# A change to a kernel

A Trainium2 kernel in Tile for eight cores. Each change is traced through the code before it is run; then its result is given, and at the end why.

## The inputs

From the reference program:

~~~python
D_MODEL = 1024
BATCH = 1
SEQ = 512
DEPTH = 1
D_MIX = D_MODEL
D_A = D_MIX // 2
D_B = D_MIX - D_A
HEAD_DIM = 64
H_A = D_A // HEAD_DIM
H_B = D_B // HEAD_DIM
N_KV = 2
GQA = H_B // N_KV
D_KV = N_KV * HEAD_DIM
CHUNK = 128
CMP_BLOCK = 32
CMP_STRIDE = 16
CMP_HIDDEN = 256
SEL_BLOCK = 64
N_SELECT = 16
WINDOW = 512
Q_BLOCK = 128
N_GATES = 3
D_IN = 2 * D_A + D_B + 6 * D_KV + N_GATES * H_B
D_FF = int(math.ceil(8 * D_MODEL / 3 / 256)) * 256
EPS = 1e-6
NEG = -1e30
FORCE = 1e4
kernel_name = "hybrid_gmlp_nsa_parallel_heads"
_first_inputs = setup_float32
_narrow_inputs = setup_float32
~~~

## The kernel

This version passes the check below. Parts that the changes do not touch are left out, as marked.

~~~python
import ml_dtypes
import numpy as np
from concourse import mybir
import concourse.bass as bass
from concourse.libnrt import PhysicalAddress, get_dma_mask_from_physical, logical_to_physical_core_id
BF = mybir.dt.bfloat16
FP = mybir.dt.float16
F32 = mybir.dt.float32
I32 = mybir.dt.int32
ACT = mybir.ActivationFunctionType
ALU = mybir.AluOpType
AX = mybir.AxisListType
ET = mybir.EngineType
NEG = -1e30
EPS = 1e-6
GROUPS = [list(range(8))]
GC = 0.044715
GS = 0.7978845608028654
def input_shard_spec():
    all3 = ("core_a", "core_b", "hbm")
    quad = ("core_b", "hbm")
    return {
        "gmlp_norm_w": (None, all3),
        "gmlp_ws": (None, all3, None, None),
        "gmlp_bs": (None, all3, None),
        "out_norm_a_w": (None, all3),
        "out_norm_b_w": (None, all3),
        "cmp_k_w1": (None, quad, None),
        "cmp_v_w1": (None, quad, None),
        "w_gate": (None, None, all3),
        "w_up": (None, None, all3),
        "w_down": (None, all3, None),
    }
def constants():
    p = np.arange(128)[:, None]
    q = np.arange(128)[None, :]
    table = np.zeros((8, 10), np.float32)
    for r in range(8):
        table[r, r] = 1.0
        table[r, 8 + r // 4] = 1.0
    cb = np.zeros((128, 1150), np.float32)
    cb[:, 0:128] = np.where(q <= p, 0.0, NEG)
    cb[:, 128:256] = np.where(p <= q, 0.0, NEG)
    cb[:, 256:384] = np.where(p <= q, 1.0, 0.0)
    cb[0:64, 384] = 1.0
    cb[64:128, 385] = 1.0
    n = np.arange(31)[None, None, :]
    t = p[:, :, None] + 128 * np.arange(4)[None, :, None]
    cb[:, 386:510] = np.where(16 * n + 31 <= t, 0.0, NEG).reshape(128, 124)
    tt = np.arange(512)[None, :]
    cb[:, 510:1022] = np.where((p < 31) & (16 * p + 31 <= tt), 0.0, NEG)
    cb[:, 1022:1086] = (p % 64 == np.arange(64)[None, :])
    m = np.arange(32)[None, :]
    for b in range(2):
        cb[:, 1086 + 32 * b:1118 + 32 * b] = (m // 16 == b) & (p % 16 == m % 16)
    cf = np.zeros((128, 128), np.float32)
    cf[:, 0:128] = (p % 32 == q % 32)
    bf = ml_dtypes.bfloat16
    return table, cb.astype(bf), cf
def kernel(tc, ins, outs):
    with tc.manual_schedule(engines={ET.PE, ET.Activation, ET.DVE, ET.Pool, ET.SP}):
        body(tc, ins, outs)
def body(tc, ins, outs):
    nc = tc.nc
    out = outs[0]
    pe, ve, sc, gp, sy = nc.tensor, nc.vector, nc.scalar, nc.gpsimd, nc.sync
    table, cb_np, cf_np = constants()
    table_d = nc.inline_tensor(table, name="core_table")
    cb_d = nc.inline_tensor(cb_np, name="const_bf")
    cf_d = nc.inline_tensor(cf_np, name="const_f32")
    sbuf = tc.sbuf_pool(name="sbuf", bufs=1)
    with sbuf as pool:
        def T(shape, dt, name):
            return pool.tile(shape, dt, name=name)
        ident = T([128, 128], BF, "ident")
        gp.memset(ident[:], 0.0)
        gp.affine_select(out=ident[:], in_=ident[:], pattern=[[-1, 128]], compare_op=ALU.not_equal, fill=1.0, base=0, channel_multiplier=1)
        ones = T([128, 128], BF, "ones")
        gp.memset(ones[:], 1.0)
        epst = T([128, 1], F32, "epst")
        ve.memset(epst[:], EPS)
        junk1 = T([128, 1], F32, "junk1")
        def preload(fn):
            sc.activation(junk1[:], epst[:], fn)
        preload(ACT.Sqrt)
        x_sb = T([128, 4, 1024], BF, "x_sb")
        xr = ins["x"][0].rearrange("(b p) c -> p b c", p=128)
        win = ins["w_in"][0].rearrange("(k p) c -> p k c", p=128)
        W = T([128, 8, 8, 64], BF, "W")
        wug = T([128, 8, 67], BF, "wug")
        wgt = T([128, 8, 24], BF, "wgt")
        wgm = T([128, 8, 24], F32, "wgm")
        gbm = T([128, 24], F32, "gbm")
        wgs = T([128, 8, 3], F32, "wgs")
        gb3 = T([128, 3], F32, "gb3")
        gb12 = T([128, 4, 3], F32, "gb12")
        nrow = T([8, 128], BF, "nrow")
        w1 = T([128, 8, 256], BF, "w1")
        crow = T([128, 128], BF, "crow")
        gp.memset(crow[:], 0.0)
        cb = T([128, 1150], BF, "cb")
        wz = T([128, 512], BF, "wz")
        ve.memset(wz[:], 0.0)
        sy.dma_start(out=nrow[:], in_=ins["norm_mix_w"][0].rearrange("(k p) -> k p", p=128))
        for b in range(4):
            sy.dma_start(out=x_sb[:, b], in_=xr[:, b])
        pid = sy.partition_id()
        grp = pid // 4
        jq = pid % 4
        vpid = ve.partition_id()
        vj = vpid % 4
        def load_kv(slot, i):
            c0 = 1536 + 128 * i
            sy.dma_start(out=W[:, :, slot, :], in_=win[:, :, c0:c0 + 128].rearrange("p k (g c) -> p k g c", g=2)[
                :, :, bass.ds(grp, 1), :].rearrange("p k g c -> p k (g c)"))
        def load_head(t, c0):
            sy.dma_start(out=t, in_=win[:, :, c0:c0 + 512].rearrange("p k (g c) -> p k g c", g=8)[
                :, :, bass.ds(pid, 1), :].rearrange("p k g c -> p k (g c)"))
        load_kv(4, 0)
        load_kv(5, 1)
        sy.dma_start(out=crow[32:40, 0:64], in_=ins["cmp_pos_k"][0, bass.ds(jq * 8, 8), :])
        sy.dma_start(out=crow[32:40, 64:128], in_=ins["cmp_pos_v"][0, bass.ds(jq * 8, 8), :])
        load_kv(0, 2)
        load_kv(1, 4)
        load_head(W[:, :, 2, :], 1024)
        load_head(W[:, :, 3, :], 512)
        for i, nm in enumerate(("cmp_k_w1", "cmp_v_w1")):
            sy.dma_start(out=w1[i * 64:(i + 1) * 64], in_=ins[nm][0].rearrange("(q d) h -> d q h", d=64))
        load_kv(6, 3)
        load_kv(7, 5)
        sy.dma_start(out=cb[:, 0:384], in_=cb_d[:, 0:384])
        oh = T([128, 10], F32, "oh")
        sy.dma_start(out=oh[:], in_=table_d[bass.ds(pid, 1), :].partition_broadcast(128).rearrange("p o c -> p (o c)"))
        load_head(wug[:, :, 0:64], 0)
        sy.dma_start(out=wgt[:], in_=win[:, :, 2304:2328])
        sy.dma_start(out=cb[:, 384:1150], in_=cb_d[:, 384:1150])
        wo = T([128, 8, 1024], BF, "wo")
        xown = T([128, 512], BF, "xown")
        wg = T([128, 8, 352], BF, "wg")
        wu = T([128, 8, 352], BF, "wu")
        wd = T([128, 3, 1024], BF, "wd")
        def load_wo(q, half):
            return sy.dma_start(out=wo[half * 64:(half + 1) * 64, 2 * q:2 * q + 2, :],
                                in_=ins["w_o"][0, half * 512 + q * 128: half * 512 + (q + 1) * 128, :].rearrange("(r p) c -> p r c", p=64))
        def behind(load, trigger):
            tc.add_manual_dep(load.ins, trigger.ins.name, mybir.DependencyInfo(mybir.DependencyClass.Sync, mybir.DependencyReason.DATA), reason="bulk loads behind the exchange")
        def load_rest(part, trigger):
            if part == 0:
                behind(load_wo(0, 0), trigger)
                for n in range(1, 7):
                    load_wo(n // 2, n % 2)
            elif part == 1:
                behind(load_wo(3, 1), trigger)
                for h in range(2):
                    sy.dma_start(out=xown[h * 64:(h + 1) * 64, :], in_=ins["x"][0, bass.ds(pid * 64, 64), h * 512:(h + 1) * 512])
                for (t, nm) in ((wg, "w_gate"), (wu, "w_up")):
                    src = ins[nm][0].rearrange("(k p) c -> p k c", p=128)
                    for q in range(2):
                        sy.dma_start(out=t[:, 4 * q:4 * q + 4, :], in_=src[:, 4 * q:4 * q + 4, :])
            else:
                for m in range(3):
                    rows = 128 if m < 2 else 96
                    d = sy.dma_start(out=wd[0:rows, m, :], in_=ins["w_down"][0, m * 128:m * 128 + rows, :])
                    if m == 0:
                        behind(d, trigger)
        gp.dma_start(out=crow[0:1, 0:64], in_=ins["out_norm_a_w"][0:1, :])
        gp.dma_start(out=crow[0:1, 64:128], in_=ins["out_norm_b_w"][0:1, :])
        gp.dma_start(out=crow[8:16, :], in_=ins["norm_ffn_w"][0].rearrange("(k p) -> k p", p=128))
        gp.dma_start(out=crow[16:17, :], in_=ins["gmlp_bs"][0])
        identh = T([128, 128], FP, "identh")
        gp.tensor_copy(identh[:], ident[:])
        vse = T([128, 4, 2, 65], FP, "vse")
        gp.memset(vse[:].rearrange("p b i c -> p (b i c)"), 1.0)
        Q = T([128, 2, 512], FP, "Q")
        gp.memset(Q[:].rearrange("p i c -> p (i c)"), 0.0)
        w2 = T([128, 2, 2, 64], BF, "w2")
        gp.dma_start(out=w2[:, :, 0, :], in_=ins["cmp_k_w2"][0].rearrange("(f p) d -> p f d", p=128))
        gp.dma_start(out=w2[:, :, 1, :], in_=ins["cmp_v_w2"][0].rearrange("(f p) d -> p f d", p=128))
        ws_sb = T([128, 128], BF, "ws_sb")
        gp.dma_start(out=ws_sb[:], in_=ins["gmlp_ws"][0, 0])
        gb24 = T([128, 24], BF, "gb24")
        gp.dma_start(out=gb24[:], in_=ins["gate_b"][0:1, :].partition_broadcast(128).rearrange("p o c -> p (o c)"))
        nvw = T([128, 64], BF, "nvw")
        gp.dma_start(out=nvw[:], in_=ins["gmlp_norm_w"][0:1, :].partition_broadcast(128).rearrange("p o c -> p (o c)"))
        vce = T([128, 65], FP, "vce")
        gp.memset(vce[:, 0:64], 0.0)
        gp.memset(vce[:, 64:65], 1.0)
        kcT = T([128, 128], FP, "kcT")
        gp.memset(kcT[:], 0.0)
        hid = T([128, 4, 128], FP, "hid")
        gp.memset(hid[:].rearrange("p a n -> p (a n)"), 0.0)
        rowv = T([128, 1], F32, "rowv")
        gp.memset(rowv[:], 0.0)
        gp.affine_select(out=rowv[:], in_=rowv[:], pattern=[[1, 1]], compare_op=ALU.is_ge, fill=NEG, base=-31, channel_multiplier=1)
        cf = T([128, 128], F32, "cf")
        gp.dma_start(out=cf[:], in_=cf_d[:, :])
        cmask, cmaskT, tmask = cb[:, 0:128], cb[:, 128:256], cb[:, 256:384]
        blk2 = cb[:, 384:386]
        cm4 = cb[:, 386:510]
        cm4T = cb[:, 510:1022]
        sel64 = cb[:, 1022:1086]
        selb = cb[:, 1086:1150]
        pair32 = cf[:]
        gident = T([128, 2, 128], FP, "gident")
        fnw = T([128, 256], BF, "fnw")
        ssx = T([128, 4], F32, "ssx")
        sq_junk = T([128, 1024], BF, "sq_junk")
        sq_junk2 = T([128, 1024], BF, "sq_junk2")
        xT = T([128, 8, 512], FP, "xT")
        rsq = T([128, 4], F32, "rsq")
        rstd = T([128, 4], F32, "rstd")
        rstdh = T([128, 4], FP, "rstdh")
        hrstd = T([128, 4], F32, "hrstd")
        rbc = T([128, 512], F32, "rbc")
        nmw32 = T([128, 8], F32, "nmw32")
        qv = T([128, 512], FP, "qv")
        ccol = T([128, 40], F32, "ccol")
# ... lines 218 to 243 left out
        with tc.psum_pool(name="ps1", bufs=1, reuse_waits="tile") as ps1:
            def B(i, shape, dt=F32):
                return ps1.tile(shape, dt, name=f"b{i}")
            tA = [B(0, [128, 4, 256], BF), B(1, [128, 4, 256], BF)]
            tB = [B(6, [128, 4, 256], BF), B(7, [128, 4, 256], BF)]
            def xpose(b):
                t = (tA, tB)[b // 2]
                for k in range(8):
                    pe.transpose(t[k // 4][:, k % 4, (b % 2) * 128:(b % 2) * 128 + 128], x_sb[:, b, k * 128:(k + 1) * 128], ident[:])
            def xcopy(s, ks, e):
                t = (tA, tB)[s]
                for k in ks:
                    o = xT[:, k, s * 256:(s + 1) * 256]
                    if e is ve:
                        ve.tensor_scalar(o, t[k // 4][:, k % 4, :], nmw32[:, k:k + 1], None, ALU.mult)
                    else:
                        sc.activation(o, t[k // 4][:, k % 4, :], ACT.Copy, scale=nmw32[:, k:k + 1])
            def square(b, e):
                if e is ve:
                    ve.tensor_tensor_reduce(sq_junk2[:], x_sb[:, b, :], x_sb[:, b, :], 1.0, 0.0, ALU.mult, ALU.add, ssx[:, b:b + 1])
                else:
                    sc.activation(sq_junk[:], x_sb[:, b, :], ACT.Square, accum_out=ssx[:, b:b + 1])
            def warm(n, tag):
                wt = B(tag, [128, 512])
                for _ in range(n):
                    pe.matmul(wt[:], lhsT=wz[:, 0:128], rhs=wz[:], start=True, stop=True)
            warm(5, 5)
            tn = B(4, [128, 8], BF)
# ... lines 272 to 276 left out
            def pair(k, i):
                return W[:, k, 2 * i:2 * i + 2, :].rearrange("p i c -> p (i c)")
            def feat(dst, i, s, n=256, ks=range(8)):
                for k in ks:
                    pe.matmul(dst[:, s * 256:s * 256 + n], lhsT=pair(k, i), rhs=xT[:, k, s * 256:s * 256 + n],
                              start=k == 0 and s == 0, stop=k == 7, skip_group_check=True)
            xpose(0)
            square(0, sc)
            xpose(1)
            square(1, ve)
            xcopy(0, range(4), ve)
            xcopy(0, range(4, 8), sc)
            xpose(2)
            xpose(3)
            feat(kc, 2, 0)
            xcopy(1, range(4), ve)
            xcopy(1, range(4, 8), sc)
            feat(kc, 2, 1)
            square(2, ve)
            square(3, sc)
            tcn = B(0, [128, 128], BF)
            pe.transpose(tcn[:], crow[:], ident[:])
# ... lines 299 to 330 left out
            with tc.collective(replica_groups=GROUPS, shared_outs=[part_all[:]], sems=1, stream="e0") as cc:
                (recv,) = cc.sems
                inc = cc.remote_dma_broadcast_einops(part_all[:], part[:].rearrange("p a b n -> p (a b n)"), remote_sem=recv, repeat="R p f -> S p R f")
                sent = cc.last_trigger
                cc.wait_inc(recv, inc, acquire=[part_all[:]])
            load_rest(0, sent)
            for g in range(2):
# ... lines 338 to 356 left out
            O = {}
            ofirst = [True, True]
            def scores(tq, between=None):
                n = 128 * (tq + 1)
                ts = slice(tq * 128, n)
                for br in range(2):
                    S = B(br, [128, 512])
                    pe.matmul(S[:, 0:n], lhsT=Q[:, br, ts], rhs=ksw[:, 0:n], start=True, stop=False, skip_group_check=True)
                    pe.matmul(S[:, tq * 128:n], lhsT=ident[:], rhs=cmask, start=False, stop=True, skip_group_check=True)
                    ve.reduce_max(negm[:, tq, br:br + 1], S[:, 0:n], axis=AX.X, negate=True)
                    if between is not None and br == 0:
                        between()
            PT = {}
            def probs(tq):
                n = 128 * (tq + 1)
                ts = slice(tq * 128, n)
                for br in range(2):
                    ST = B(2 + br, [128, 512])
# ... lines 375 to 380 left out
                    P = pool.tile([128, 512], BF, name="PT", bufs=6)
                    PT[tq, br] = P
                    sc.activation(P[:, 0:n], ST[:, 0:n], ACT.Exp)
            def weigh(tq):
                g = tq // 2
                if g not in O:
                    O[g] = B(4 + g, [128, 2, 3, 65])
                for br in range(2):
                    for sb in range(tq + 1):
                        pe.matmul(O[g][:, tq % 2, 1 + br, :], lhsT=PT[tq, br][:, sb * 128:(sb + 1) * 128], rhs=vse[:, sb, br, :],
                                  start=ofirst[g], stop=False, skip_group_check=True)
                        ofirst[g] = False
            def gelu_square(nm):
                xh, sq, inner, g = [t[:].rearrange("p b c -> p (b c)") for t in xg[nm]]
                sc.activation(sq, xh, ACT.Square)
            def gelu_inner(nm):
                xh, sq, inner, g = [t[:].rearrange("p b c -> p (b c)") for t in xg[nm]]
                ve.scalar_tensor_tensor(inner, sq, 1.0 / (4 * GC), xh, ALU.add, ALU.mult)
            def gelu_tanh(nm):
                xh, sq, inner, g = [t[:].rearrange("p b c -> p (b c)") for t in xg[nm]]
                sc.activation(sq, inner, ACT.Tanh, scale=GS * 8 * GC)
            def gelu_out(nm):
                xh, sq, inner, g = [t[:].rearrange("p b c -> p (b c)") for t in xg[nm]]
                ve.scalar_tensor_tensor(g, sq, 1.0, xh, ALU.add, ALU.mult)
# ... lines 405 to 428 left out
            def zug_mm(ks):
                for k in ks:
                    for b in range(4):
                        pe.matmul(zug[:, b, :], lhsT=xT[:, k, b * 128:(b + 1) * 128], rhs=wug[:, k, :], start=k == 0 and b == 0, stop=k == 7, skip_group_check=True)
            zug_mm(range(4))
            pcv = B(7, [128, 96])
            for f in range(2):
                pe.matmul(pcv[:, 0:31], lhsT=w2[:, f].rearrange("p i c -> p (i c)"), rhs=hid[:, f, 0:31], start=f == 0, stop=f == 1, skip_group_check=True)
            for f in range(2):
                pe.matmul(pcv[:, 32:96], lhsT=hid[:, 2 + f, :], rhs=w2[:, f, 1, :], start=False, stop=f == 1, skip_group_check=True)
            scores(1)
            ve.tensor_copy(kcT[0:64, 0:31], pcv[0:64, 0:31])
            ve.tensor_scalar(vce[:, 0:64], pcv[:, 32:96], 0.5, None, ALU.mult)
            gelu_out("v")
            gp.tensor_tensor(gsq[:], gv[:], gv[:], ALU.mult)
# ... lines 444 to 446 left out
            for tq in range(4):
                pe.matmul(Sc[:, tq, :], lhsT=Q[:, 0, tq * 128:(tq + 1) * 128], rhs=kcT[:, 0:31], start=tq == 0, stop=False, skip_group_check=True)
            pe.matmul(Sc[:].rearrange("p b n -> p (b n)"), lhsT=ident[:], rhs=cm4, start=False, stop=True, skip_group_check=True)
            ve.reduce_max(negc[:], Sc[:], axis=AX.X, negate=True)
            weigh(3)
            probs(1)
            STc = B(7, [128, 512])
            for tq in range(4):
                pe.matmul(STc[:, tq * 128:(tq + 1) * 128], lhsT=negc[:, tq:tq + 1].to_broadcast([128, 128]), rhs=ident[:], start=tq == 0, stop=False, skip_group_check=True)
            pe.matmul(STc[:], lhsT=kcT[:], rhs=Q[:, 0, :], start=False, stop=False, skip_group_check=True)
            pe.matmul(STc[:], lhsT=ident[:], rhs=cm4T, start=False, stop=True, skip_group_check=True)
            PTc = T([128, 512], BF, "PTc")
            sc.activation(PTc[:], STc[:], ACT.Exp)
            zug_mm(range(4, 8))
            ve.reduce_sum(ssv[:], gsq[:], axis=AX.X)
            ssv_all = T([128, 8, 4], F32, "ssv_all")
            with tc.collective(replica_groups=GROUPS, shared_outs=[ssv_all[:]], sems=1, stream="e1") as cc:
                (recv,) = cc.sems
                inc = cc.remote_dma_broadcast_einops(ssv_all[:], ssv[:], remote_sem=recv, repeat="R p f -> S p R f")
                sent = cc.last_trigger
                cc.wait_inc(recv, inc, acquire=[ssv_all[:]])
            load_rest(1, sent)
            gp.tensor_tensor(gvw[:], gv[:], nvw[:].unsqueeze(1).to_broadcast([128, 4, 64]), ALU.mult)
            ve.tensor_tensor(zg[:], zug[:, :, 64:67], rstd[:].unsqueeze(2).to_broadcast([128, 4, 3]), ALU.mult)
            ve.tensor_tensor(xg["u"][0][:], zug[:, :, 0:64], hrstd[:].unsqueeze(2).to_broadcast([128, 4, 64]), ALU.mult)
            ve.tensor_tensor(zg[:], zg[:], gb12[:], ALU.add)
            gelu_square("u")
            sc.activation(gate[:], zg[:], ACT.Tanh, scale=0.5)
            weigh(2)
            probs(0)
            gelu_inner("u")
            ve.reduce_sum(sst[:], ssv_all[:].rearrange("p r b -> p b r"), axis=AX.X)
            gelu_tanh("u")
            preload(ACT.Sqrt)
            tw = B(0, [128, 128], BF)
            pe.transpose(tw[:], ws_sb[:], ident[:])
# ... lines 483 to 486 left out
            def compressed(g):
                for tq in range(2 * g, 2 * g + 2):
                    pe.matmul(O[g][:, tq % 2, 0, :], lhsT=PTc[:, tq * 128:(tq + 1) * 128], rhs=vce[:], start=False, stop=True, skip_group_check=True)
            compressed(1)
            weigh(1)
            compressed(0)
            weigh(0)
            warm(8, 0)
            tg = [slice(2 * g, 2 * g + 2) for g in range(2)]
            for g in (1, 0):
                ve.reciprocal(rec[:, tg[g]], O[g][:, :, :, 64])
            ve.scalar_tensor_tensor(rec[:], gate[:], 1.0, rec[:], ALU.add, ALU.mult)
            for g in (1, 0):
                ve.tensor_tensor(ot[:, tg[g]], O[g][:, :, :, 0:64], rec[:, tg[g]].unsqueeze(3).to_broadcast([128, 2, 3, 64]), ALU.mult)
                if g == 1:
                    ve.tensor_tensor(gvn[:], gvw[:], rv[:].unsqueeze(2).to_broadcast([128, 4, 64]), ALU.mult)
                    pa = B(6, [128, 256])
                    pe.matmul(pa[:], lhsT=wsT[:], rhs=gvn[:].rearrange("p b c -> p (b c)"), start=True, stop=True)
# ... lines 505 to 508 left out
            for g in (1, 0):
                ve.tensor_tensor(mixtok[:, tg[g], 1, :], oacc[:, tg[g]], ot[:, tg[g], 2], ALU.add)
                for tq in range(2 * g, 2 * g + 2):
                    pe.transpose(mp[:, tq, :], mixtok[:, tq].rearrange("p i c -> p (i c)"), ident[:])
            ve.tensor_scalar(mixw[:], mp[:].rearrange("p b t -> p (b t)"), nab, None, ALU.mult)
            sc.activation(mix[:], mp[:].rearrange("p b t -> p (b t)"), ACT.Square)
            warm(7, 0)
        mixr = T([128, 8, 64], BF, "mixr")
        mixs = T([128, 8, 64], BF, "mixs")
        for i, (dst, src) in enumerate(((mixr, mixw), (mixs, mix))):
            with tc.collective(replica_groups=GROUPS, shared_outs=[dst[:]], sems=1, stream=f"e2{i}") as cc:
                (recv,) = cc.sems
                inc = cc.remote_dma_broadcast_einops(dst[:], src[:], remote_sem=recv, rearrange="R p (S f) -> S p R f")
                sent = cc.last_trigger
                cc.wait_inc(recv, inc, acquire=[dst[:]])
        load_rest(2, sent)
        for q in range(4):
            gp.dma_start(out=fnw[q * 32:(q + 1) * 32, :], in_=ins["final_norm_w"][q * 256:(q + 1) * 256].partition_broadcast(32))
        xra = T([128, 512], BF, "xra")
        xrb = T([128, 512], BF, "xrb")
        hT = [T([128, 2, 64], BF, f"hT{c}") for c in range(4)]
        hall = [T([128, 8, 128], BF, f"hall{c}") for c in range(4)]
        xsq = [T([128, 256], BF, f"xsq{i}") for i in range(2)]
        j1 = T([128, 512], BF, "j1")
        with tc.psum_pool(name="ps3", bufs=1, reuse_waits="tile") as ps3:
            wt3, pst, px0, px1, pp, spare, poa, pob = [ps3.tile([128, 512], F32, name=nm) for nm in ("wt3", "pst", "px0", "px1", "pp", "spare", "poa", "pob")]
            px = [px0, px1]
            def warm3(n):
                for _ in range(n):
                    pe.matmul(wt3[:], lhsT=wz[:, 0:128], rhs=wz[:], start=True, stop=True)
            for R in range(8):
                if R == 6:
                    for r in range(8):
                        for h in range(2):
                            pe.matmul(pst[h * 64:(h + 1) * 64, 0:2], lhsT=mixs[:, r, :], rhs=blk2, start=r == 0, stop=r == 7, skip_group_check=True)
                for c, po in enumerate((poa, pob)):
                    sl = slice(c * 64, c * 64 + 64)
                    for h in range(2):
                        pe.matmul(po[h * 64:(h + 1) * 64, :], lhsT=mixr[sl, R, :], rhs=wo[sl, R, h * 512:(h + 1) * 512],
                                  start=R == 0, stop=R == 7, skip_group_check=True)
            rs = T([128, 2], F32, "rs")
            sc.activation(rs[:], pst[:, 0:2], ACT.Sqrt, bias=epst[:], scale=1.0 / 512)
            ve.reciprocal(rs[:], rs[:])
            warm3(3)
            for i in range(2):
                c = slice(i * 256, i * 256 + 256)
                sc.activation(xra[:, c], poa[:, c], ACT.Copy, scale=rs[:, 0:1])
                ve.scalar_tensor_tensor(xrb[:, c], pob[:, c], rs[:, 1:2], xown[:, c], ALU.mult, ALU.add)
            for i in range(2):
                for j, src in enumerate((xra, xrb)):
                    for c in range(2):
                        k = 2 * i + c
                        pe.matmul(px[i][:, c * 128:(c + 1) * 128], lhsT=src[:, k * 128:(k + 1) * 128], rhs=ident[:],
                                  start=j == 0 and c == 0, stop=j == 1, skip_group_check=True)
                sc.activation(xsq[i][:], px[i][:, 0:256], ACT.Square)
            warm3(1)
            for n in range(8):
                pe.matmul(pp[:, 0:64], lhsT=ones[:], rhs=xsq[n // 4][:, (n % 4) * 64:(n % 4) * 64 + 64], start=n == 0, stop=n == 7)
            warm3(7)
            r1q = T([128, 64], F32, "r1q")
            sc.activation(r1q[:], pp[:, 0:64], ACT.Sqrt, bias=epst[:], scale=1.0 / 1024)
            preload(ACT.Silu)
            r1 = T([128, 64], F32, "r1")
            ve.reciprocal(r1[:], r1q[:])
            for c in range(4):
                for h in range(2):
                    ve.scalar_tensor_tensor(hT[c][:, h, :], px[c // 2][:, (c % 2) * 128 + h * 64:(c % 2) * 128 + h * 64 + 64], ccol[:, 8 + h * 4 + c:9 + h * 4 + c], r1[:], ALU.mult, ALU.mult)
                with tc.collective(replica_groups=GROUPS, shared_outs=[hall[c][:]], sems=1, stream=f"e3{c}") as cc:
                    (recv,) = cc.sems
                    inc = cc.remote_dma_broadcast_einops(hall[c][:], hT[c][:].rearrange("p h t -> p (h t)"), remote_sem=recv, repeat="R p f -> S p R f")
                    cc.wait_inc(recv, inc, acquire=[hall[c][:]])
        act = T([128, 3, 4, 8, 16], BF, "act")
        ysb = [[T([128, 2, 256], BF, f"ysb{s}{q}") for q in range(4)] for s in range(2)]
        yall = [[T([128, 2, 256], BF, f"yall{s}{q}") for q in range(4)] for s in range(2)]
        fin = [T([128, 256], BF, f"fin{s}") for s in range(2)]
        fall = [T([128, 8, 256], BF, f"fall{s}") for s in range(2)]
        ss2 = [T([128, 1], F32, f"ss2{s}") for s in range(2)]
        r2 = [T([128, 1], F32, f"r2{s}") for s in range(2)]
        for s in range(2):
            gp.memset(fall[s][:].rearrange("p r f -> p (r f)"), 0.0)
        with tc.psum_pool(name="ps4", bufs=1, reuse_waits="tile") as ps4:
            def F(i, shape):
                return ps4.tile(shape, F32, name=f"f{i}")
            acc = [[F(2 * m + i, [128, 512]) for i in range(2)] for m in range(3)]
            ysum = [F(6 + s, [128, 256]) for s in range(2)]
            for s in range(2):
                for j, src in enumerate((xra, xrb)):
                    for q in range(2):
                        for h in range(2):
                            p0 = (h * 2 + q) * 32
                            pe.matmul(ysum[s][p0:p0 + 32, :], lhsT=sel64[h * 64:(h + 1) * 64, s * 32:(s + 1) * 32], rhs=src[h * 64:(h + 1) * 64, q * 256:(q + 1) * 256],
                                      start=j == 0, stop=False, skip_group_check=True, tile_position=(h * 64, p0))
            for c in range(4):
                hv = hall[c][:].rearrange("p r (h t) -> p r h t", h=2)
                for m in range(3):
                    w = 128 if m < 2 else 96
                    for i, wt in enumerate((wg, wu)):
                        for h in range(2):
                            pe.matmul(acc[m][i][0:w, :], lhsT=wt[:, h * 4 + c, m * 128:m * 128 + w], rhs=hv[:, :, h, :],
                                      start=c == 0 and h == 0, stop=c == 3 and h == 1)
            for m in range(3):
                w = 128 if m < 2 else 96
                sg = pool.tile([128, 512], BF, name="sg", bufs=2)
                sc.activation(sg[0:w, :], acc[m][0][0:w, :], ACT.Silu)
                ve.tensor_tensor(act[0:w, m].rearrange("p b s i -> p s b i"), acc[m][1][0:w, :].rearrange("p (s b i) -> p s b i", s=8, b=4),
                                 sg[0:w, :].rearrange("p (s b i) -> p s b i", s=8, b=4), ALU.mult)
            preload(ACT.Sqrt)
            def down(s, q):
                u = 4 * s + q
                py = F(u % 6, [128, 2, 256])
                for m in range(3):
                    w = 128 if m < 2 else 96
                    for b in range(2):
                        pe.matmul(py[:, b, :], lhsT=act[0:w, m, 2 * s + b].rearrange("p s i -> p (s i)"), rhs=wd[0:w, m, q * 256:(q + 1) * 256],
                                  start=m == 0 and b == 0, stop=m == 2, skip_group_check=True)
                if u % 2 == 0:
                    ve.tensor_copy(ysb[s][q][:], py[:])
                else:
                    sc.activation(ysb[s][q][:], py[:], ACT.Copy)
                o = yall[s][q]
                with tc.collective(replica_groups=GROUPS, shared_outs=[o[:]], sems=1, stream=f"e4{u % 4}") as cc:
                    (recv,) = cc.sems
                    inc = cc.remote_dma_broadcast_einops(o[:], ysb[s][q][:], remote_sem=recv, rearrange="R (S i) b f -> S (R i) b f", sizes={"i": 16})
                    cc.wait_inc(recv, inc, acquire=[o[:]])
            def final(s):
                for q in range(4):
                    for b in range(2):
                        pe.matmul(ysum[s][q * 32:(q + 1) * 32, :], lhsT=selb[:, b * 32:(b + 1) * 32], rhs=yall[s][q][:, b, :], start=False, stop=b == 1,
                                  skip_group_check=True, tile_position=(0, q * 32))
                sc.activation(j1[:, 0:256], ysum[s][:], ACT.Square, accum_out=ss2[s][:])
                pp2 = F(2 + s, [128, 1])
                pe.matmul(pp2[:], lhsT=pair32, rhs=ss2[s][:], start=True, stop=True)
                sc.activation(r2[s][:], pp2[:], ACT.Sqrt, bias=epst[:], scale=1.0 / 1024)
                ve.reciprocal(r2[s][:], r2[s][:])
                ve.scalar_tensor_tensor(fin[s][:], ysum[s][:], r2[s][:], fnw[:], ALU.mult, ALU.mult)
                send(s)
            def send(s):
                with tc.collective(replica_groups=GROUPS, shared_outs=[fall[s][:]], sems=1, stream=f"e5{s}") as cc:
                    (recv,) = cc.sems
                    for arm in tc.SwitchCoreId([ET.Pool], n=128):
                        rank = arm.logical % 8
                        chip = arm.logical - rank
                        phys = [logical_to_physical_core_id(chip + r, 0) for r in range(8)]
                        dst = PhysicalAddress.from_phys(phys[0])
                        masks = [get_dma_mask_from_physical(p, phys[0]) for p in phys]
                        cc.remote_dma(fall[s][:, rank, :], fin[s][:], remote_sem=recv, pid=dst.pnc, routing_id=dst.rid, dma_engine_mask=masks[rank])
                        if rank == 0:
                            cc.wait_inc(recv, sum(bin(k).count("1") for k in masks), acquire=[fall[s][:]])
            def store(s):
                for q in range(4):
                    o = out[0, :, q * 256:(q + 1) * 256].rearrange("(r s t) f -> s t r f", s=2, t=32)[s]
                    sy.dma_start(out=o, in_=fall[s][q * 32:(q + 1) * 32, :, :])
            for s in range(2):
                for q in range(4):
                    down(s, q)
            for s in range(2):
                final(s)
                store(s)
~~~

## The check

Each version is built for the chip and then run in the instruction-level simulator with its race detector on. The run must end, and the outputs must be finite and agree with the reference within bounds. A version can fail by a data race, a semaphore race, a deadlock, NaN or inf, wrong values, a read of memory that it has not written, or a refusal by the build. The simulator fills memory that was never written with NaN and refuses most reads of bytes that still belong to an earlier tile. Tile gives a tile its slot at its first write; tiles of one tag take their slots in the order in which the code first writes them, while other ready work may be reordered; a deadlock over slots is found when the kernel is built.

## Change 1, to the kernel above

~~~diff
--- before.py
+++ after.py
@@ -38,7 +38,7 @@
     for r in range(8):
         table[r, r] = 1.0
         table[r, 8 + r // 4] = 1.0
-    cb = np.zeros((128, 1150), np.float32)
+    cb = np.zeros((128, 1342), np.float32)
     cb[:, 0:128] = np.where(q <= p, 0.0, NEG)
     cb[:, 128:256] = np.where(p <= q, 0.0, NEG)
     cb[:, 256:384] = np.where(p <= q, 1.0, 0.0)
@@ -49,12 +49,15 @@
     cb[:, 386:510] = np.where(16 * n + 31 <= t, 0.0, NEG).reshape(128, 124)
     tt = np.arange(512)[None, :]
     cb[:, 510:1022] = np.where((p < 31) & (16 * p + 31 <= tt), 0.0, NEG)
-    cb[:, 1022:1086] = (p % 64 == np.arange(64)[None, :])
     m = np.arange(32)[None, :]
-    for b in range(2):
-        cb[:, 1086 + 32 * b:1118 + 32 * b] = (m // 16 == b) & (p % 16 == m % 16)
+    for b in range(4):
+        for par in range(2):
+            i = 1022 + (2 * b + par) * 32
+            cb[:, i:i + 32] = (p % 64 // 16 == b) & (p % 16 == m % 16) & (m // 16 == par)
+    for par in range(2):
+        cb[:, 1278 + 32 * par:1310 + 32 * par] = (m // 16 == par) & (p % 16 == m % 16)
     cf = np.zeros((128, 128), np.float32)
-    cf[:, 0:128] = (p % 32 == q % 32)
+    cf[:, 0:128] = (p % 16 == q % 16)
     bf = ml_dtypes.bfloat16
     return table, cb.astype(bf), cf
 def kernel(tc, ins, outs):
@@ -98,7 +101,7 @@
         w1 = T([128, 8, 256], BF, "w1")
         crow = T([128, 128], BF, "crow")
         gp.memset(crow[:], 0.0)
-        cb = T([128, 1150], BF, "cb")
+        cb = T([128, 1342], BF, "cb")
         wz = T([128, 512], BF, "wz")
         ve.memset(wz[:], 0.0)
         sy.dma_start(out=nrow[:], in_=ins["norm_mix_w"][0].rearrange("(k p) -> k p", p=128))
@@ -133,7 +136,7 @@
         sy.dma_start(out=oh[:], in_=table_d[bass.ds(pid, 1), :].partition_broadcast(128).rearrange("p o c -> p (o c)"))
         load_head(wug[:, :, 0:64], 0)
         sy.dma_start(out=wgt[:], in_=win[:, :, 2304:2328])
-        sy.dma_start(out=cb[:, 384:1150], in_=cb_d[:, 384:1150])
+        sy.dma_start(out=cb[:, 384:1342], in_=cb_d[:, 384:1342])
         wo = T([128, 8, 1024], BF, "wo")
         xown = T([128, 512], BF, "xown")
         wg = T([128, 8, 352], BF, "wg")
@@ -198,11 +201,12 @@
         blk2 = cb[:, 384:386]
         cm4 = cb[:, 386:510]
         cm4T = cb[:, 510:1022]
-        sel64 = cb[:, 1022:1086]
-        selb = cb[:, 1086:1150]
-        pair32 = cf[:]
+        selx = cb[:, 1022:1278]
+        selp = cb[:, 1278:1342]
+        same16 = cf[:]
         gident = T([128, 2, 128], FP, "gident")
-        fnw = T([128, 256], BF, "fnw")
+        fnw = T([128, 128], BF, "fnw")
+        fall = [nc.dram_tensor(f"fall{b}", [8, 16, 1024], BF) for b in range(4)]
         ssx = T([128, 4], F32, "ssx")
         sq_junk = T([128, 1024], BF, "sq_junk")
         sq_junk2 = T([128, 1024], BF, "sq_junk2")
@@ -522,12 +526,13 @@
                 sent = cc.last_trigger
                 cc.wait_inc(recv, inc, acquire=[dst[:]])
         load_rest(2, sent)
-        for q in range(4):
-            gp.dma_start(out=fnw[q * 32:(q + 1) * 32, :], in_=ins["final_norm_w"][q * 256:(q + 1) * 256].partition_broadcast(32))
+        for e in range(8):
+            sy.dma_start(out=fnw[e * 16:(e + 1) * 16, :], in_=ins["final_norm_w"][e * 128:(e + 1) * 128].partition_broadcast(16))
         xra = T([128, 512], BF, "xra")
         xrb = T([128, 512], BF, "xrb")
         hT = [T([128, 2, 64], BF, f"hT{c}") for c in range(4)]
         hall = [T([128, 8, 128], BF, f"hall{c}") for c in range(4)]
+        hfirst = [T([128, 8, 64], BF, f"hfirst{h}") for h in range(2)]
         xsq = [T([128, 256], BF, f"xsq{i}") for i in range(2)]
         j1 = T([128, 512], BF, "j1")
         with tc.psum_pool(name="ps3", bufs=1, reuse_waits="tile") as ps3:
@@ -570,41 +575,46 @@
             preload(ACT.Silu)
             r1 = T([128, 64], F32, "r1")
             ve.reciprocal(r1[:], r1q[:])
+            def share(o, src, stream):
+                with tc.collective(replica_groups=GROUPS, shared_outs=[o], sems=1, stream=stream) as cc:
+                    (recv,) = cc.sems
+                    inc = cc.remote_dma_broadcast_einops(o, src, remote_sem=recv, repeat="R p f -> S p R f")
+                    cc.wait_inc(recv, inc, acquire=[o])
             for c in range(4):
                 for h in range(2):
                     ve.scalar_tensor_tensor(hT[c][:, h, :], px[c // 2][:, (c % 2) * 128 + h * 64:(c % 2) * 128 + h * 64 + 64], ccol[:, 8 + h * 4 + c:9 + h * 4 + c], r1[:], ALU.mult, ALU.mult)
-                with tc.collective(replica_groups=GROUPS, shared_outs=[hall[c][:]], sems=1, stream=f"e3{c}") as cc:
-                    (recv,) = cc.sems
-                    inc = cc.remote_dma_broadcast_einops(hall[c][:], hT[c][:].rearrange("p h t -> p (h t)"), remote_sem=recv, repeat="R p f -> S p R f")
-                    cc.wait_inc(recv, inc, acquire=[hall[c][:]])
+                    if c == 0:
+                        share(hfirst[h][:], hT[c][:, h, :], f"e3f{h}")
+                if c > 0:
+                    share(hall[c][:], hT[c][:].rearrange("p h t -> p (h t)"), f"e3{c}")
+        def hview(c, h):
+            return hfirst[h][:] if c == 0 else hall[c][:].rearrange("p r (h t) -> p r h t", h=2)[:, :, h, :]
         act = T([128, 3, 4, 8, 16], BF, "act")
-        ysb = [[T([128, 2, 256], BF, f"ysb{s}{q}") for q in range(4)] for s in range(2)]
-        yall = [[T([128, 2, 256], BF, f"yall{s}{q}") for q in range(4)] for s in range(2)]
-        fin = [T([128, 256], BF, f"fin{s}") for s in range(2)]
-        fall = [T([128, 8, 256], BF, f"fall{s}") for s in range(2)]
-        ss2 = [T([128, 1], F32, f"ss2{s}") for s in range(2)]
-        r2 = [T([128, 1], F32, f"r2{s}") for s in range(2)]
-        for s in range(2):
-            gp.memset(fall[s][:].rearrange("p r f -> p (r f)"), 0.0)
+        ysb = [T([128, 1024], BF, f"ysb{b}") for b in range(4)]
+        yall = [T([128, 1024], BF, f"yall{b}") for b in range(4)]
+        fin = [T([128, 128], BF, f"fin{b}") for b in range(4)]
+        ss2 = [T([128, 1], F32, f"ss2{b}") for b in range(4)]
+        r2 = [T([128, 1], F32, f"r2{b}") for b in range(4)]
         with tc.psum_pool(name="ps4", bufs=1, reuse_waits="tile") as ps4:
             def F(i, shape):
                 return ps4.tile(shape, F32, name=f"f{i}")
             acc = [[F(2 * m + i, [128, 512]) for i in range(2)] for m in range(3)]
-            ysum = [F(6 + s, [128, 256]) for s in range(2)]
-            for s in range(2):
-                for j, src in enumerate((xra, xrb)):
-                    for q in range(2):
+            ysum = [F(6 + i, [128, 2, 128]) for i in range(2)]
+            for i in range(2):
+                for n, (j, b, e2) in enumerate([(j, b, e2) for j in range(2) for b in range(2) for e2 in range(2)]):
+                    src = (xra, xrb)[j]
+                    for par in range(2):
                         for h in range(2):
-                            p0 = (h * 2 + q) * 32
-                            pe.matmul(ysum[s][p0:p0 + 32, :], lhsT=sel64[h * 64:(h + 1) * 64, s * 32:(s + 1) * 32], rhs=src[h * 64:(h + 1) * 64, q * 256:(q + 1) * 256],
-                                      start=j == 0, stop=False, skip_group_check=True, tile_position=(h * 64, p0))
+                            e, p0, rows = h * 4 + e2 * 2 + par, (h * 2 + e2) * 32, slice(h * 64, h * 64 + 64)
+                            t0 = ((2 * b + i) * 2 + par) * 32
+                            pe.matmul(ysum[i][p0:p0 + 32, b, :], lhsT=selx[rows, t0:t0 + 32], rhs=src[rows, (e % 4) * 128:(e % 4) * 128 + 128],
+                                      start=j == 0 and b == 0 and par == 0, stop=False, skip_group_check=True, tile_position=(h * 64, p0))
             for c in range(4):
-                hv = hall[c][:].rearrange("p r (h t) -> p r h t", h=2)
-                for m in range(3):
-                    w = 128 if m < 2 else 96
-                    for i, wt in enumerate((wg, wu)):
-                        for h in range(2):
-                            pe.matmul(acc[m][i][0:w, :], lhsT=wt[:, h * 4 + c, m * 128:m * 128 + w], rhs=hv[:, :, h, :],
+                for h in range(2):
+                    for m in range(3):
+                        w = 128 if m < 2 else 96
+                        for i, wt in enumerate((wg, wu)):
+                            pe.matmul(acc[m][i][0:w, :], lhsT=wt[:, h * 4 + c, m * 128:m * 128 + w], rhs=hview(c, h),
                                       start=c == 0 and h == 0, stop=c == 3 and h == 1)
             for m in range(3):
                 w = 128 if m < 2 else 96
@@ -613,37 +623,32 @@
                 ve.tensor_tensor(act[0:w, m].rearrange("p b s i -> p s b i"), acc[m][1][0:w, :].rearrange("p (s b i) -> p s b i", s=8, b=4),
                                  sg[0:w, :].rearrange("p (s b i) -> p s b i", s=8, b=4), ALU.mult)
             preload(ACT.Sqrt)
-            def down(s, q):
-                u = 4 * s + q
-                py = F(u % 6, [128, 2, 256])
-                for m in range(3):
+            def down(b):
+                py = [F((2 * b + h) % 6, [128, 512]) for h in range(2)]
+                order = [(m, h) for m in range(3) for h in range(2)] if b == 0 else [(m, h) for h in range(2) for m in range(3)]
+                for m, h in order:
                     w = 128 if m < 2 else 96
-                    for b in range(2):
-                        pe.matmul(py[:, b, :], lhsT=act[0:w, m, 2 * s + b].rearrange("p s i -> p (s i)"), rhs=wd[0:w, m, q * 256:(q + 1) * 256],
-                                  start=m == 0 and b == 0, stop=m == 2, skip_group_check=True)
-                if u % 2 == 0:
-                    ve.tensor_copy(ysb[s][q][:], py[:])
-                else:
-                    sc.activation(ysb[s][q][:], py[:], ACT.Copy)
-                o = yall[s][q]
-                with tc.collective(replica_groups=GROUPS, shared_outs=[o[:]], sems=1, stream=f"e4{u % 4}") as cc:
+                    pe.matmul(py[h][:], lhsT=act[0:w, m, b].rearrange("p s i -> p (s i)"), rhs=wd[0:w, m, h * 512:(h + 1) * 512], start=m == 0, stop=m == 2)
+                ve.tensor_copy(ysb[b][:, 0:512], py[0][:])
+                sc.activation(ysb[b][:, 512:1024], py[1][:], ACT.Copy)
+                with tc.collective(replica_groups=GROUPS, shared_outs=[yall[b][:]], sems=1, stream=f"e4{b}") as cc:
                     (recv,) = cc.sems
-                    inc = cc.remote_dma_broadcast_einops(o[:], ysb[s][q][:], remote_sem=recv, rearrange="R (S i) b f -> S (R i) b f", sizes={"i": 16})
-                    cc.wait_inc(recv, inc, acquire=[o[:]])
-            def final(s):
-                for q in range(4):
-                    for b in range(2):
-                        pe.matmul(ysum[s][q * 32:(q + 1) * 32, :], lhsT=selb[:, b * 32:(b + 1) * 32], rhs=yall[s][q][:, b, :], start=False, stop=b == 1,
-                                  skip_group_check=True, tile_position=(0, q * 32))
-                sc.activation(j1[:, 0:256], ysum[s][:], ACT.Square, accum_out=ss2[s][:])
-                pp2 = F(2 + s, [128, 1])
-                pe.matmul(pp2[:], lhsT=pair32, rhs=ss2[s][:], start=True, stop=True)
-                sc.activation(r2[s][:], pp2[:], ACT.Sqrt, bias=epst[:], scale=1.0 / 1024)
-                ve.reciprocal(r2[s][:], r2[s][:])
-                ve.scalar_tensor_tensor(fin[s][:], ysum[s][:], r2[s][:], fnw[:], ALU.mult, ALU.mult)
-                send(s)
-            def send(s):
-                with tc.collective(replica_groups=GROUPS, shared_outs=[fall[s][:]], sems=1, stream=f"e5{s}") as cc:
+                    inc = cc.remote_dma_broadcast_einops(yall[b][:], ysb[b][:], remote_sem=recv, rearrange="R (S i) f -> S (R i) f", sizes={"i": 16})
+                    cc.wait_inc(recv, inc, acquire=[yall[b][:]])
+            def total(b):
+                y = ysum[b % 2][:, b // 2, :]
+                for e in range(8):
+                    pe.matmul(ysum[b % 2][(e // 2) * 32:(e // 2) * 32 + 32, b // 2, :], lhsT=selp[:, (e % 2) * 32:(e % 2) * 32 + 32], rhs=yall[b][:, e * 128:(e + 1) * 128],
+                              start=False, stop=e % 2 == 1, skip_group_check=True, tile_position=(0, (e // 2) * 32))
+                sc.activation(j1[:, 0:128], y, ACT.Square, accum_out=ss2[b][:])
+            def norm(b):
+                pp2 = F(2 + b % 2, [128, 1])
+                pe.matmul(pp2[:], lhsT=same16, rhs=ss2[b][:], start=True, stop=True)
+                sc.activation(r2[b][:], pp2[:], ACT.Sqrt, bias=epst[:], scale=1.0 / 1024)
+                ve.reciprocal(r2[b][:], r2[b][:])
+                ve.scalar_tensor_tensor(fin[b][:], ysum[b % 2][:, b // 2, :], r2[b][:], fnw[:], ALU.mult, ALU.mult)
+            def send(b):
+                with tc.collective(replica_groups=GROUPS, shared_outs=[fall[b][:]], sems=1, stream=f"e5{b}") as cc:
                     (recv,) = cc.sems
                     for arm in tc.SwitchCoreId([ET.Pool], n=128):
                         rank = arm.logical % 8
@@ -651,16 +656,21 @@
                         phys = [logical_to_physical_core_id(chip + r, 0) for r in range(8)]
                         dst = PhysicalAddress.from_phys(phys[0])
                         masks = [get_dma_mask_from_physical(p, phys[0]) for p in phys]
-                        cc.remote_dma(fall[s][:, rank, :], fin[s][:], remote_sem=recv, pid=dst.pnc, routing_id=dst.rid, dma_engine_mask=masks[rank])
+                        cc.remote_dma(fall[b][rank].rearrange("i (e c) -> e i c", e=8), fin[b][:], remote_sem=recv, pid=dst.pnc, routing_id=dst.rid, dma_engine_mask=masks[rank])
                         if rank == 0:
-                            cc.wait_inc(recv, sum(bin(k).count("1") for k in masks), acquire=[fall[s][:]])
-            def store(s):
-                for q in range(4):
-                    o = out[0, :, q * 256:(q + 1) * 256].rearrange("(r s t) f -> s t r f", s=2, t=32)[s]
-                    sy.dma_start(out=o, in_=fall[s][q * 32:(q + 1) * 32, :, :])
-            for s in range(2):
-                for q in range(4):
-                    down(s, q)
-            for s in range(2):
-                final(s)
-                store(s)
+                            cc.wait_inc(recv, sum(bin(k).count("1") for k in masks), acquire=[fall[b][:]])
+            def store(b):
+                sy.dma_start(out=out[0].rearrange("(r b i) f -> b r i f", b=4, i=16)[b], in_=fall[b][:, :, :])
+            for b in range(3):
+                down(b)
+            total(0)
+            down(3)
+            norm(0)
+            total(1)
+            norm(1)
+            for b in range(4):
+                if b > 1:
+                    total(b)
+                    norm(b)
+                send(b)
+                store(b)
~~~

### Trace

1. Hunks, in order.
   - `constants`: `cb` grows to 1342 columns, with eight 32-column selectors from 1022 and two from 1278. `cf` becomes `p % 16 == q % 16`.
   - SBUF tile `cb` and its second load follow the new width.
   - Views become `selx`, `selp`, `same16`; `fnw` is [128,128]; `fall` becomes four DRAM tensors [8,16,1024].
   - `fnw` is loaded by eight SP DMAs instead of four Pool DMAs. `hfirst` is added.
   - The c=0 share is split by h through `share`; `hview` selects the operand.
   - `ysb`, `yall`, `fin`, `ss2`, `r2` are now per 16-token block, and the SBUF `fall` tiles with their memsets are removed.
   - `ysum` becomes two banks of [128,2,128]. The gate/up loops swap h and m.
   - `down`, `total`, `norm`, `send`, `store` are rewritten with a new final order.

2. Constant columns. For b=0, par=0, i=1022; for b=3, par=1, i=1022+7·32=1246, ending at 1278. `selp` ends at 1278+64=1342. The load `cb[:, 384:1342]` covers both, so the columns agree.

3. Do the first accumulations of `ysum` clear each other? Take i=0.
   - Trip j=0,b=0,e2=0,par=0: h=0 writes partitions 0-31 with start, h=1 writes 64-95 with start.
   - par=1 follows without start on the same columns: it adds, filling rows 16-31, and its zeros leave rows 0-15 alone.
   - e2=1 starts quadrants 1 and 3 in the same way.
   - For b=1, columns 128-255, the bits are clear after those starts, so par=0 overwrites and par=1 adds. All j=1 trips add.
   - The Trainium skill's page on PSUM makes a clear cover bank × written quadrant. Each quadrant is started once, before anything else is put in it.

4. Different row tiles h=0 and h=1 share a bank. Their p0 is `(h * 2 + e2) * 32`, hence quadrants 0-1 against 2-3. The measured collision is for one bank × quadrant, which these never share.

5. Index meaning. e=h*4+e2*2+par lands at partition e*16+i. The source columns `(e % 4) * 128` of half h are global columns e*128. t0 uses block 2*b+i, and `ysum[b % 2][:, b // 2, :]` inverts this: block 3 is i=1, slot 1. `fnw[e * 16:(e + 1) * 16]` takes norm columns e*128, matching.

6. MLP shares. `hfirst[h]` is [128,8,64] and gives 512 columns for `acc`. For c=0,h=0 all six (m,i) groups start in six separate banks; c=3,h=1 stops each. `hall[0]` is neither written nor read. `hT[0][:, 1, :]` is written after the first half is sent, in other bytes.

7. `down(b)`: banks (0,1), (2,3), (4,5), then (0,1). Each `py[h]` is 512 fp32, one bank. At b=0 the m/h interleave opens groups in two different banks, so neither start clears the other. `down(3)` needs f0 and f1 free; the copies of `down(0)` precede it in program order. `act[0:w, m, b]` gives 128 columns in order (s i), and the exchange puts peer R at rows R*16+i of `yall[b]`.

8. `total(b)`: e=0 writes quadrant 0 via `selp` par 0, e=1 the same quadrant via par 1, e=7 quadrant 3. All have start=False over bits already set, so they add to the residual. `same16` sums the eight column chunks of one token: 8·128=1024, matching the scale.

9. Can `total(2)` write bank 6 while `norm(0)` reads its other slot? Both use tile `ysum[0]`. `norm(0)` comes earlier, and Tile serializes same-bank accesses of two engines within a tensor. `pp2` reuses f2 and f3, whose earlier `py` tiles were copied out; at b=2 the reuse follows the Sqrt read of b=0.

10. Waits across cores. Every core issues down 0,1,2, total 0, down 3, norm 0. `total(0)` needs only the peers' `down(0)`, which is behind nothing from block 3. Later sends need their own `fin[b]`, and only rank 0 waits for them. No cycle appears.

11. New DMA operands. `fall[b][rank].rearrange("i (e c) -> e i c", e=8)` is [8,16,128] against `fin[b]` [128,128]: 16384 elements each, in matching order. Element (e,i,c) lands at row i, column e*128+c. Whether the builder accepts differing ranks, and how a peer's DRAM tensor is addressed, the printed lines do not show; the Trainium skill does not say. The `fnw` loads on SP resemble the SP load of `norm_mix_w` into a bf16 tile. The dtype of `final_norm_w` is not printed apart from this.

12. Who writes `fall[b]` before `store(b)` reads it? The destination is `dst = PhysicalAddress.from_phys(phys[0])`: all eight ranks write into core 0's copy. On core 0 the slices rank 0..7 cover [8,16,1024] completely, and `cc.wait_inc(... acquire=[fall[b][:]])` sits under `if rank == 0`, before the store. Core 0 is covered.

13. Cores 1 to 7: no remote DMA targets their `fall[b]`, and the wait is skipped. Before, `gp.memset(fall[s][:]..., 0.0)` wrote every byte locally, so the unconditional store read zeros there. The diff removes both memsets and adds no write for the DRAM tensors.

14. Is `store(b)` confined to core 0? It is `sy.dma_start(out=out[0].rearrange(...)[b], in_=fall[b][:, :, :])`, outside `SwitchCoreId`, so all eight cores execute it. Nor does the declaration initialise: `nc.dram_tensor(f"fall{b}", [8, 16, 1024], BF)` carries no data, unlike `inline_tensor`. On rank 1 at b=0, all 8·16·1024 elements read were never written; b=3 is the same. The read is certain on every schedule.

15. Token order of the store: `(r b i)` with b=4, i=16 gives token r*64+b*16+i, matching the 64-token ownership. Core 0's values are right.

16. Weighing. The arithmetic, banks, accumulation bits and queue order hold. The one definite fault is the store on ranks 1-7 from DRAM that nobody wrote, once protected by the memset. It should first appear as a read of unwritten memory; if only NaN is noticed, as non-finite output on those cores. It would stay hidden only if DRAM were exempt from the check and only core 0's output counted. Builder refusal of the DRAM destination is a lesser possibility. The forecast is an unwritten read at `store(0)`.

Verdict before the run: it reads memory that it has not written, or goes out of bounds (chance of passing: 42 in 100).

### Result

The version produced NaN or inf.

~~~text
concourse.bass_interp.WorkerFailure: Worker process crashed during simulation: 3 (exit code 1), 5 (exit code 1), 7 (exit code 1)
Worker 3 raised bass_rust.NonfiniteError: fall0 has 131072 nan elements, 100%
(The other workers' errors are in this exception's `raised`, and on stderr.)
~~~

## Trying a fix

Steps 12 to 14 found this. `fall0` is `fall[0]`, and 131072 is 8·16·1024, all of it. Worker 3 is a rank that no `remote_dma` targets, yet its `store(0)` reads the tensor. A local fill must precede each collective, as the removed memsets did.

~~~diff
--- before.py
+++ after.py
@@ -529,4 +529,7 @@
         for e in range(8):
             sy.dma_start(out=fnw[e * 16:(e + 1) * 16, :], in_=ins["final_norm_w"][e * 128:(e + 1) * 128].partition_broadcast(16))
+        for b in range(4):
+            for h in range(2):
+                sy.dma_start(out=fall[b][:, :, h * 512:(h + 1) * 512].rearrange("r i f -> (r i) f"), in_=wz[:])
         xra = T([128, 512], BF, "xra")
         xrb = T([128, 512], BF, "xrb")
~~~

Two copies of the [128, 512] zero tile `wz` cover the 128 rows of 1024 columns of each `fall[b]`, so every rank's store reads written data. No SBUF is added. On core 0 the fill must land before the peers' writes; `shared_outs` should order that, as it did for the memsets. The risk is that this ordering, or the addressing of a peer's DRAM tensor, fails for a DRAM destination. A pass is more likely than not. Chance of passing: 76 in 100.

The patched version passed the check.

The pass confirms the unwritten buffer and the order of fill and peer writes in the simulator; nothing was run on a chip. It mainly quiets the check: seven cores store zeros as before the change, and core 0's values still come from the sends. "A local fill must precede each collective" is false for core 0, whose slices the eight sends cover; there the fill is redundant and adds two SP copies per block that the peers' writes follow. On the other seven cores nothing is sent into the buffer, so the fill need only precede the store.

## Why change 1 failed

The rule comes from the checker: never-written memory holds NaN. `nc.dram_tensor` brings no data and the sends here fill core 0's copy only, so the store that all eight cores run needs a local writer on the other seven. Before the change `gp.memset(fall[s][:]..., 0.0)` was that writer.

On a chip the seven cores would copy leftover DRAM bytes into outputs that are not used, while core 0's buffer is filled and acquired before its store; only the checker objects.

The trace in hindsight. The forecast named the right fault, buffer and store, but not the kind of failure: the verdict and step 16 expected a report of an unwritten read first, and the run reported non-finite data. Steps 12 to 14 decided it: a single destination, the removed memsets, and a store on every core.

Two statements about waits are false. Step 13 says "the wait is skipped" on cores 1 to 7, and step 10 says "only rank 0 waits for them". `store` comes after the join, so it waits on every core for the largest count over the arms, and the join pads the other arms up to it. That padded wait brings no data, so the finding stands.

The failing run settles step 16's doubt whether DRAM is exempt from the check. The pass of the patched version settles step 11's doubt: the builder takes the DRAM destination and its differing ranks, and the values agree with the reference.

To carry over. When the memset of a gather buffer is dropped, as here in a move from SBUF to DRAM, check on every core that runs the later store who writes the buffer, above all where the sends target one core only.
